# A change to a kernel

A Trainium2 kernel in Tile. Each change is traced through the code before it is run; then its result is given, and at the end why.

## The inputs

From the reference program:

~~~python
D_MODEL = 2048
BATCH = 1
SEQ = 256
DEPTH = 1
D_MIX = D_MODEL
D_LRU = D_MIX // 2
D_RET = D_MIX - D_LRU
LRU_BLOCKS = 8
LRU_BLOCK_W = D_LRU // LRU_BLOCKS
CONV_W = 4
LRU_C = 8.0
RET_HEADS = 8
RET_HD = D_RET // RET_HEADS
CHUNK = 128
ROPE_BASE = 10000.0
D_FF = ((8 * D_MODEL + 3 * 256 - 1) // (3 * 256)) * 256
EPS = 1e-6
SPLITS = (D_LRU, 2 * D_LRU, 2 * D_LRU + D_RET, 2 * D_LRU + 2 * D_RET, 2 * D_LRU + 3 * D_RET)
D_IN = 2 * D_LRU + 4 * D_RET
kernel_name = "hymba_rglru_retention_hybrid"
_drawn_inputs = setup_inputs
def setup_inputs(seed: int = 0) -> dict:
    key = jax.random.key(seed)
    ks = jax.random.split(key, 20)
    f32 = jnp.float32
    def nrm(k, shape, scale):
        return jax.random.normal(k, shape, f32) * scale
    u = jax.random.uniform(ks[8], (DEPTH, D_LRU), f32, 0.9, 0.999)
    s = u ** (1.0 / LRU_C)
    lru_lambda = jnp.log(s) - jnp.log1p(-s)
    return {
        "x": nrm(ks[0], (BATCH, SEQ, D_MODEL), 1.0),
        "ln1_w": 1.0 + nrm(ks[1], (DEPTH, D_MODEL), 0.02),
        "w_in": nrm(ks[2], (DEPTH, D_MODEL, D_IN), D_MODEL ** -0.5),
        "conv_w": nrm(ks[3], (DEPTH, CONV_W, D_LRU), CONV_W ** -0.5),
        "conv_b": nrm(ks[4], (DEPTH, D_LRU), 0.01),
        "gate_a_w": nrm(ks[5], (DEPTH, LRU_BLOCKS, LRU_BLOCK_W, LRU_BLOCK_W), LRU_BLOCK_W ** -0.5),
        "gate_a_b": nrm(ks[6], (DEPTH, D_LRU), 0.01),
        "gate_x_w": nrm(ks[7], (DEPTH, LRU_BLOCKS, LRU_BLOCK_W, LRU_BLOCK_W), LRU_BLOCK_W ** -0.5),
        "gate_x_b": nrm(ks[9], (DEPTH, D_LRU), 0.01),
        "lru_lambda": lru_lambda,
        "ret_gn_w": 1.0 + nrm(ks[10], (DEPTH, D_RET), 0.02),
        "w_out": nrm(ks[11], (DEPTH, D_MIX, D_MODEL), D_MIX ** -0.5),
        "ln2_w": 1.0 + nrm(ks[12], (DEPTH, D_MODEL), 0.02),
        "w_ffn_gate": nrm(ks[13], (DEPTH, D_MODEL, D_FF), D_MODEL ** -0.5),
        "w_ffn_up": nrm(ks[14], (DEPTH, D_MODEL, D_FF), D_MODEL ** -0.5),
        "w_ffn_down": nrm(ks[15], (DEPTH, D_FF, D_MODEL), D_FF ** -0.5),
        "final_norm_w": 1.0 + nrm(ks[16], (D_MODEL,), 0.02),
    }
def setup_inputs(seed=0):
    import zlib
    import numpy as np
    out = dict(_drawn_inputs(seed))
    spreads = {}
    factors = {'ln1_w': 2.929,
     'conv_b': 9.048,
     'gate_a_b': 64.0,
     'gate_x_b': 64.0,
     'ret_gn_w': 6.952,
     'ln2_w': 4.275,
     'final_norm_w': 8.456}
    for name, (base, spread) in spreads.items():
        noise = np.random.default_rng([zlib.crc32(name.encode()), seed]).standard_normal(out[name].shape)
        drawn = base * np.exp(spread * noise) if base else spread * noise
        out[name] = __import__('jax').numpy.asarray(drawn.astype(out[name].dtype))
    for name, factor in factors.items():
        out[name] = (out[name] * factor).astype(out[name].dtype)
    return out
~~~

## The kernel

This version passes the check below. Parts that the changes do not touch are left out, as marked.

~~~python
import math
from contextlib import ExitStack
import concourse.bass as bass
import concourse.tile as tile
from concourse import mybir
from concourse._compat import with_exitstack
F32 = mybir.dt.float32
F32R = mybir.dt.float32r
AF = mybir.ActivationFunctionType
ALU = mybir.AluOpType
PSUM = bass.MemoryType.PSUM
P = 128
D = 2048
S = 256
KT = D // P
DFF = 5632
FT = DFF // P
NLRU = 8
NH = 8
EPS = 1e-6
# ... lines 21 to 37 stand in the diff
    epool = early.enter_context(tc.tile_pool(name="conv", bufs=2))
    tpool = early.enter_context(tc.tile_pool(name="tmp", bufs=8))
    late = []
    pmm = ctx.enter_context(tc.tile_pool(name="pmm", bufs=4, space=PSUM))
    paux = ctx.enter_context(tc.tile_pool(name="paux", bufs=4, space=PSUM))
    counter = [0]
    def nm(s):
        counter[0] += 1
        return f"{s}_{counter[0]}"
    def act_tile(name, dt=F32):
        return apool.tile([P, 512], dt, tag="act", name=nm(name))
    def res_tile(name, dt=F32):
        return xpool.tile([P, 512], dt, tag="xh", name=nm(name))
    def late_tile(name, dt=F32):
        return late[0].tile([P, 512], dt, tag="late", name=nm(name))
    def tmp(name):
        return tpool.tile([P, S], F32, tag="tmp", name=nm(name))
    def bank(name):
        return pmm.tile([P, 512], F32, tag="mm", name=nm(name))
    def aux(name):
        return paux.tile([P, 512], F32, tag="aux", name=nm(name))
    xt = []
    for i in range(KT // 2):
        xt.append(xpool.tile([P, 512], F32, tag="xh", name=f"x_{i}"))
    small = cpool.tile([P, N_SMALL], F32, name="small")
    def xs(k):
        return xt[k // 2][:, (k % 2) * S : (k % 2) * S + S]
    ident = cpool.tile([P, P], F32, name="ident")
    ones = cpool.tile([P, P], F32, name="ones")
# ... lines 67 to 72 left out
    for _ in range(9):
        pe.matmul(ps_warm[:, :P], ones, ones, start=True, stop=True)
    def col(c):
        return small[:, c : c + 1]
    def split(dst_h, dst_l, src):
        act.copy(out=dst_h, in_=src)
        v.tensor_tensor(out=dst_l, in0=src, in1=dst_h.bitcast(F32), op=ALU.subtract)
    class Unit:
        n_loads = 2
        def __init__(self, src, pieces=1, before=None, after=None):
            self.src, self.pieces, self.before, self.after = src, pieces, before, after
            self.h, self.l = [], []
        def load(self, j):
            raw = rpool.tile([P, 1024], F32, tag="raw", name=nm("raw"))
            h = wpool.tile([P, 1024], F32R, tag="wh", name=nm("wh"))
# ... lines 88 to 101 left out
        def part(self, k, w, c0, cw):
# ... lines 103 to 106 left out
    program = []
    def mm_fm(ps, wh, wl, hl, first, last):
        pe.matmul(ps, wh, hl, start=first, stop=False)
# ... lines 110 to 120 left out
        pe.matmul(ps, ah, wh, start=first, stop=False)
        pe.matmul(ps, ah, wl, start=False, stop=False)
        pe.matmul(ps, al, wh, start=False, stop=last)
    def halves(ps, dst):
        act.copy(out=dst, in_=ps[:, S : 2 * S])
        v.tensor_tensor(out=dst, in0=ps[:, :S], in1=dst, op=ALU.add)
    def fm_tile(unit, acts, order, post, one=False, room=bank):
        def run():
            ps = room("fm")
            for n, k in enumerate(order):
                if n == 8 and halfway:
                    halfway.pop()()
                wh, wl = unit.part(k, P, 0, P)
                if one:
                    mm_fm1(ps[:, :S], wh, wl, acts[k], n == 0, n == len(order) - 1)
                else:
                    mm_fm(ps, wh, wl, acts[k], n == 0, n == len(order) - 1)
            post(ps)
        program.append(([unit], run))
    def tm_block(units, acts, post, together=1, split=()):
        pieces = [(0, 0, 512)] + [(1, c0, cw) for c0, cw in split or [(0, 512)]]
        ps = {}
        def mm(unit, i, k, piece):
            t, c0, cw = piece
            wh, wl = unit.part(k, 512, c0, cw)
            first, last = i == 0 and k == 0, i == len(units) - 1 and k == 3
            mm_tm(ps[piece][:, c0 : c0 + cw], acts(4 * i + k), t, wh, wl, first, last)
        def chunk(first, group):
            def run():
                if first == 0:
                    for piece in pieces:
                        ps[piece] = bank("tm")
                its = [(unit, first + n, k) for n, unit in enumerate(group) for k in range(4)]
                if first + len(group) < len(units):
                    for it in its:
                        for piece in pieces:
                            mm(*it, piece)
                    return
                for piece in pieces:
                    for it in its:
                        mm(*it, piece)
                    t, c0, cw = piece
                    post(t, ps[piece], c0, cw)
# ... lines 164 to 180 left out
    def rsqrt_small(dst, var, scale, n):
        t0 = cpool.tile([P, n], F32, name=nm("rs0"))
        t1 = cpool.tile([P, n], F32, name=nm("rs1"))
        act.activation(out=t1, in_=var, func=AF.Sqrt, scale=scale, bias=eps_t)
        v.tensor_scalar(out=t0, in0=var, scalar1=scale, scalar2=EPS, op0=ALU.mult, op1=ALU.add)
        v.reciprocal(out=t1, in_=t1)
        v.tensor_tensor(out=t0, in0=t0, in1=t1, op=ALU.mult)
        v.tensor_tensor(out=t0, in0=t0, in1=t1, op=ALU.mult)
        v.tensor_scalar(out=t0, in0=t0, scalar1=-0.5, scalar2=1.5, op0=ALU.mult, op1=ALU.add)
        v.tensor_tensor(out=dst, in0=t0, in1=t1, op=ALU.mult)
    def rms_scale(sumsq, r_tok, r_bc, then=None):
        ps = aux("rms")
# ... lines 193 to 209 left out
    r2_tok = cpool.tile([P, 2], F32, name="r2_tok")
    sumsq = cpool.tile([P, 512], F32, name="sumsq")
    u = [None] * KT
    def make_u(k):
        hl = act_tile("u", F32R)
# ... lines 215 to 220 left out
    def squares():
        for i in range(KT // 2):
            sq = act_tile("sq") if i else sumsq
# ... lines 224 to 233 left out
    hs = [None] * 4
    def pair(lst, n, name):
        if lst[n // 2] is None:
            lst[n // 2] = act_tile(name)
        return lst[n // 2][:, (n % 2) * S : (n % 2) * S + S]
# ... lines 239 to 253 left out
        for _ in range(3):
# ... lines 255 to 280 left out
    def lru_gate(n):
        c = pair(xc, n, "xc")
        ps = aux("gate")
# ... lines 284 to 287 left out
        act.activation(out=r, in_=ps[:, :S], func=AF.Sigmoid, bias=col(C_BA + n))
        act.activation(out=i, in_=ps[:, S:], func=AF.Sigmoid, bias=col(C_BX + n))
        t = pair(tt, n, "tt")
        act.activation(out=t, in_=r, func=AF.Tanh, scale=c2[:, n : n + 1])
        v.tensor_scalar(out=t, in0=t, scalar1=TINY, scalar2=None, op0=ALU.max)
        pool.tensor_tensor(out=pair(iu, n, "iu"), in0=i, in1=c, op=ALU.mult)
    root = [None] * 4
    def lru_roots():
        for i in range(4):
            root[i] = act_tile("root")
            act.activation(out=root[i], in_=tt[i], func=AF.Sqrt)
    def lru_scan(n):
        t, s = pair(tt, n, "tt"), pair(root, n, "root")
        p, a, b = tmp("p"), tmp("a"), tmp("b")
        v.scalar_tensor_tensor(out=p, in0=t, scalar=1.0, in1=s, op0=ALU.add, op1=ALU.mult)
        v.reciprocal(out=p, in_=p)
        v.scalar_tensor_tensor(out=a, in0=t, scalar=1.0, in1=s, op0=ALU.subtract, op1=ALU.mult)
        v.scalar_tensor_tensor(out=a, in0=a, scalar=-1.0, in1=p, op0=ALU.mult, op1=ALU.mult)
        act.activation(out=b, in_=s, func=AF.Square)
        v.tensor_tensor(out=b, in0=b, in1=t, op=ALU.add)
# ... lines 308 to 314 stand in the diff
        v.tensor_tensor(out=g, in0=g, in1=r1, op=ALU.mult)
        act.activation(out=q, in_=g, func=AF.Square, scale=math.sqrt(0.044715))
# ... lines 317 to 326 stand in the diff
    decay = [None] * NH
    qk = {}
    vv = [None] * 4
    sg = [None] * 4
    oo = [None] * 4
    def load_ret():
        for h in range(NH):
            decay[h] = act_tile("decay")
            pool.dma_start(out=decay[h][:, :384], in_=A["decay"][h])
# ... lines 336 to 339 left out
    def qk_half(which, j, e, ps):
        t = tmp("qk")
        halves(ps, t)
        half[(which, j, e)] = t
        if e == 1:
            a, b = half.pop((which, j, 0)), t
            o = act_tile("rope")
# ... lines 347 to 351 left out
            for g in range(2):
                rows, cs = slice(64 * g, 64 * g + 64), slice(S * g, S * g + S)
# ... lines 354 to 365 left out
    def head(h):
        cs = slice(S * (h % 2), S * (h % 2) + S)
        q, k = qk[("q", h // 2)][:, cs], qk[("k", h // 2)][:, cs]
        ps = aux("sc")
# ... lines 370 to 373 left out
        def pv():
# ... lines 375 to 380 left out
            for t in range(2):
# ... lines 382 to 384 left out
                st = epool.tile([P, 6], F32, tag="st", name=nm("st"))
                v.bn_stats(out=st, in_=oo[2 * t + c][:, o : o + P])
                v.bn_aggr(out=mv[:, 8 * c + 4 * t + h % 4, :], in_=st)
        defer(1, pv)
    mv = cpool.tile([P, 16, 2], F32, name="mv")
    gr = cpool.tile([P, 16], F32, name="gr")
    gnh = cpool.tile([P, NH], F32, name="gnh")
    gm = cpool.tile([P, 16], F32, name="gm")
    def group_norm(c):
        ns = slice(8 * c, 8 * c + 8)
        rsqrt_small(gr[:, ns], mv[:, ns, 1], 1.0, 8)
        v.scalar_tensor_tensor(out=gm[:, ns], in0=mv[:, ns, 0], scalar=-1.0, in1=gr[:, ns], op0=ALU.mult, op1=ALU.mult)
        for t in range(2):
            o = oo[2 * t + c]
            for h in range(4):
                n = 8 * c + 4 * t + h
                oh = o[:, h * P : h * P + P]
                act.activation(out=oh, in_=oh, func=AF.Identity, scale=gr[:, n : n + 1], bias=gm[:, n : n + 1])
            v.tensor_tensor(out=o, in0=o, in1=sg[2 * t + c], op=ALU.mult)
        if c == 0:
            v.tensor_scalar(out=gnh, in0=small[:, C_GN : C_GN + NH], scalar1=0.5, scalar2=None, op0=ALU.mult)
    def ret_y(h):
        ps = aux("yt")
# ... lines 408 to 425 stand in the diff
                a11, a21, a12, a22 = (f[:, n * P : n * P + P] for n in range(4))
                g = act_tile("s")
                s1, s2, s3, s4 = (g[:, n * P : n * P + P] for n in range(4))
                v.tensor_tensor(out=s1, in0=a22, in1=a21, op=ALU.subtract)
# ... lines 430 to 472 stand in the diff
        n_loads = 2
        def __init__(self, src, sums, before=None):
            self.src, self.sums, self.before = src, sums, before
            self.parts = {}
            self.apart = False
        def cut(self, names, raw):
            if self.apart:
                for n, name in enumerate(names):
                    self.parts[name] = act_tile("bh", F32R), act_tile("bl", F32R)
                    split(*self.parts[name], raw[:, n * 512 : n * 512 + 512])
                return
            h, l = (wpool.tile([P, 1024], F32R, tag=g, name=nm(g)) for g in ("wh", "wl"))
            split(h, l, raw)
            for n, name in enumerate(names):
                self.parts[name] = h[:, n * 512 : n * 512 + 512], l[:, n * 512 : n * 512 + 512]
        def load(self, half):
            r = rpool.tile([P, 1024], F32, tag="raw", name=nm("raw"))
            nc.sync.dma_start(out=r, in_=self.src[:, half * 1024 : half * 1024 + 1024])
            if half == 0 and self.before:
                self.before()
            if not self.sums:
# ... lines 494 to 501 left out
            self.add(r)
            self.cut(("t1", "t3"), self.ra)
            self.cut(("t2", "t4"), r)
        def add(self, r):
            b11, b12, b22, b21 = self.ra[:, :512], self.ra[:, 512:], r[:, :512], r[:, 512:]
            for dst, a, b in ((b11, b11, b12), (b12, b12, b22), (b22, b11, b22), (b21, b22, b21)):
                v.tensor_tensor(out=dst, in0=a, in1=b, op=ALU.add)
    EIGHT = (
        ("c11", "a11", "b11"), ("c12", "a11", "b12"), ("c22", "a21", "b12"), ("c21", "a21", "b11"),
        ("c11", "a12", "b21"), ("c12", "a12", "b22"), ("c22", "a22", "b22"), ("c21", "a22", "b21"),
    )
    LAST = tuple(e for c in ("c11", "c21", "c12", "c22") for e in EIGHT if e[0] == c)
    SEVEN = (
        ("p1", "a11", "b11"), ("c11", "a12", "b21"), ("c12", "s4", "b22"),
        ("p5", "s1", "t1"), ("p6", "s2", "t2"), ("p7", "s3", "t3"), ("c21", "a22", "t4"),
    )
    def room(m):
        return (aux, bank)[m % 2]
    def three(p, left, right, first, last, onto=False):
        (ah, al), (bh, bl) = left, right
# ... lines 522 to 528 stand in the diff
            todo += [(i, *e, 0, 512) for e in (SEVEN if q.sums else EIGHT if i < len(quads) - 1 else LAST)]
        for c, c0, cw, *some in tail:
            four = [(n, c, a, b, c0, cw, i) for i in range(n, len(quads)) for o, a, b in EIGHT if o == c[:3]]
            todo += four[some[0] if some else slice(None)]
        firsts, lasts = {}, {}
        for m, (_, c, *_) in enumerate(todo):
            firsts.setdefault(c, m)
            lasts[c] = m
        closed = {c: max([firsts[c]] + [m for m, e in enumerate(todo) if e[:2] < (n,) and e[1] == c]) for c in early}
        at = [0]
        def step(i):
            def run():
                while at[0] < len(todo) and todo[at[0]][0] == i:
                    m, (_, c, a, b, c0, cw, *q) = at[0], todo[at[0]]
                    if firsts[c] == m:
                        ps[c] = room(index + (c[0] == "p" or len(c) > 3))(c)
                    q = q[0] if q else i
                    right = tuple(t[:, c0 : c0 + cw] for t in quads[q].parts[b])
                    p, shut = ps[c][:, c0 : c0 + cw], closed.get(c, len(todo))
                    three(p, lefts[q][a], right, firsts[c] == m, m in (lasts[c], shut), m > shut)
                    if shut == m:
                        early[c]()
# ... lines 551 to 562 stand in the diff
                    step(n)()
            program.append((quads[n:], end))
    class Shared(Quad):
        hl = None, None
        def load(self, half):
            r = rpool.tile([P, 1024], F32, tag="raw", name=nm("raw"))
            nc.sync.dma_start(out=r, in_=self.src[:, half * 1024 : half * 1024 + 1024])
            h, l = self.hl
            if half == 0:
                self.ra = r
                h, l = self.hl = [wpool.tile([P, 1024], F32R, tag=g, name=nm(g)) for g in ("wh", "wl")]
                self.parts["b11"] = h[:, :512], l[:, :512]
                split(*self.parts["b11"], r[:, :512])
                return
            self.add(r)
            self.parts["t2"] = h[:, 512:], l[:, 512:]
            split(*self.parts["t2"], r[:, :512])
            self.cut(("t1", "t3"), self.ra)
            self.parts["t4"] = act_tile("t4h", F32R), act_tile("t4l", F32R)
            split(*self.parts["t4"], r[:, 512:])
    class Direct(Quad):
        n_loads = 1
        def __init__(self, shared):
            super().__init__(shared.src, True)
            self.shared = shared
        def load(self, half):
            r = rpool.tile([P, 1024], F32, tag="raw", name=nm("raw"))
# ... lines 590 to 610 stand in the diff
            v.tensor_tensor(out=p, in0=ps["c12"], in1=p1, op=ALU.subtract)
            v.tensor_tensor(out=q, in0=p, in1=ps["c22"], op=ALU.subtract)
# ... lines 613 to 677 stand in the diff
                for t, g in enumerate(gated):
                    o = c * S + t * P
# ... lines 680 to 706 stand in the diff
                    else:
                        defer(2, lambda b=b: turn(b))
        return post
    fw = [None] * 4
    def load_fw():
        for c in range(4):
            fw[c] = late_tile("fw")
            nc.sync.dma_start(out=fw[c], in_=A["final_norm_w"][c * 512 : c * 512 + 512].partition_broadcast(P))
    ssq = cpool.tile([P, 2, 5], F32, name="ssq")
    pre = cpool.tile([P, 2], F32, name="pre")
    m3 = cpool.tile([P, 2], F32, name="m3")
    r3 = cpool.tile([P, 2], F32, name="r3")
    rw3 = cpool.tile([P, 2], F32, name="rw3")
    dl = [None] * (FT // 2)
# ... lines 721 to 727 stand in the diff
            h = htok[tile_of(c)]
            t = a
            if b is not None:
                t = act_tile("part")
                v.tensor_tensor(out=t, in0=a, in1=b, op=ALU.subtract)
            v.tensor_tensor(out=h, in0=h, in1=t, op=op)
            return t
        def post(c):
            if c == "p1":
                ps["a1"] = act_tile("part")
                act.copy(out=ps["a1"], in_=ps[c])
                into("c11", ps["a1"])
            elif c == "p7":
                n = act_tile("n")
                v.tensor_tensor(out=n, in0=ps["p6"], in1=ps["a1"], op=ALU.subtract)
                into("c12", n, ps["p5"])
                m = into("c21", n, ps["p7"], ALU.subtract)
                into("c22", m, ps["p5"])
            elif c[0] == "c":
                cb, t = tile_of(c)
                if d and c[:3] == "c22":
                    c0 = S * (c == "c22b")
                    down_post(cb, t, c0, S, ps[c][:, c0 : c0 + S])
                else:
                    h = htok[cb, t]
                    v.tensor_tensor(out=h, in0=ps[c], in1=h, op=ALU.add)
                    down_post(cb, t, 0, 512)
        n = FT // 2
        quads = [
            Quad(A["w_down"][d * n + i], i in SUMMED_DOWN, (lambda i=i: make(i)) if d == 0 else None) for i in range(n)
        ]
        if d:
            quads[-1].apart = quads[-2].apart = True
        tail = [("c11", 0, 512), ("c12", 0, 512), ("c21", 0, 512)]
        def half_over():
            h = htok[3, 1][:, S:]
            act.copy(out=h, in_=ps["c22"][:, S:])
            v.tensor_tensor(out=ps["c22b"][:, S:], in0=ps["c22b"][:, S:], in1=h, op=ALU.add)
        early = {}
        if d:
            early["c22"] = lambda: v.tensor_tensor(out=ps["c22"], in0=ps["c22"], in1=htok[3, 1], op=ALU.add)
            early["c22b"] = half_over
            tail[:0] = [("c22b", S, S, slice(0, 1))]
# ... lines 771 to 777 stand in the diff
        f = fw[cb][:, c0 : c0 + cw]
        n = cb + (c0 > 0)
        j = act_tile("junk")
        act.activation(out=j[:, :cw], in_=src, func=AF.Square, accum_out=ssq[:, t, n : n + 1])
        p = pre[:, t : t + 1]
        if cb < 3:
            pool.tensor_tensor(out=h, in0=h, in1=f, op=ALU.mult)
            if cb == 2:
                if t == 0:
                    act.activation(out=warm, in_=ssq[:, t, n : n + 1], func=AF.Sqrt)
                v.tensor_reduce(out=p, in_=ssq[:, t, :3], axis=mybir.AxisListType.X, op=ALU.add)
                v.tensor_scalar(out=p, in0=p, scalar1=1.0 / D, scalar2=EPS, op0=ALU.mult, op1=ALU.add)
            return
        if c0 + cw < 512:
            v.tensor_scalar(out=p, in0=ssq[:, t, n : n + 1], scalar1=1.0 / D, scalar2=p, op0=ALU.mult, op1=ALU.add)
            v.tensor_tensor(out=h, in0=src, in1=f, op=ALU.mult)
            return
        q, r, w = ssq[:, t, n : n + 1], r3[:, t : t + 1], m3[:, t : t + 1]
        act.activation(out=r, in_=q, func=AF.Sqrt, scale=1.0 / D, bias=p)
        v.tensor_scalar(out=w, in0=q, scalar1=1.0 / D, scalar2=p, op0=ALU.mult, op1=ALU.add)
        v.tensor_tensor(out=h, in0=src, in1=f, op=ALU.mult)
# ... lines 799 to 827 left out
        act.copy(out=vv[2 * t], in_=ps)
# ... lines 829 to 841 left out
    for n in range(NLRU):
        def post(ps, n=n):
            defer(max(1, 4 - n), lambda: lru_in(n, ps))
            defer(max(9, 12 - n), lambda: lru_gate(n))
            if n == NLRU - 1:
                defer(10, lru_roots)
                for m in range(NLRU):
                    defer((12, 15, 18, 20, 22, 24, 26, 28)[m], lambda m=m: lru_scan(m))
        fm_tile(Unit(A["w_lx"][n]), u, range(KT), post, room=aux if n in (2, 3, 6, 7) else bank)
    first = [True]
    for which in ("k", "q"):
        for j in range(4):
            for e in range(2):
                def post(ps, which=which, j=j, e=e):
                    if first[0]:
                        rope_tables()
                        first[0] = False
                    if (which, j, e) == ("q", 1, 0):
                        load_ret()
                    qk_half(which, j, e, ps)
                fm_tile(Unit(A["w_" + which][2 * j + e]), u, range(KT), post)
    tm_block([Unit(A["w_v"][4 + i]) for i in range(4)], lambda k: u[k], lambda t, ps, c0, cw: v_out(1, t, ps))
    for c in range(2):
        def post(t, ps, c0, cw, c=c):
            rg_out(c, t, ps)
            if t == 1:
                defer(2, lambda: group_norm(c))
                for h in range(4):
                    defer(4 + h // 2, lambda h=h: ret_y(4 * c + h))
        tm_block([Unit(A["w_rg"][4 * c + i]) for i in range(4)], lambda k: u[k], post)
# ... lines 872 to 887 stand in the diff
    loads = [(un, j) for units, _ in program for un in units for j in range(un.n_loads)]
    done, need = 0, 0
    for step, (units, run) in enumerate(program):
        need += sum(un.n_loads for un in units)
        while done < min(len(loads), need + AHEAD):
            un, j = loads[done]
            un.load(j)
            done += 1
        if head_at <= step < head_at + NH:
            head(step - head_at)
        run()
# ... lines 899 to 901 left out
def _fm(w, np):
    k, n = w.shape
    return w.reshape(k // P, P, n // P, P).transpose(2, 1, 0, 3).reshape(n // P, P, k)
def _tm(w, np):
# ... lines 906 to 908 left out
def _sides(w):
    k, n = w.shape
    a = w.reshape(k, n // 1024, 2, 512)
    return (a[:, :, e].reshape(k, n // 2) for e in range(2))
def _quads(left, right, np):
    k, n = left.shape
    a, b = (w.reshape(k // 256, 2, P, n // 512, 512).transpose(3, 0, 1, 2, 4) for w in (left, right))
    q = np.stack([a[:, :, 0], b[:, :, 0], b[:, :, 1], a[:, :, 1]], axis=3)
    return q.reshape(n // 512 * (k // 256), P, 2048)
# ... lines 918 to 924 left out
def kernel(**inputs):
# ... lines 926 to 928 left out
    f32 = np.float32
    g = {k: np.asarray(a) for k, a in inputs.items()}
    w_in = g["w_in"][0]
    seg = [w_in[:, i * 1024 : i * 1024 + 1024] for i in range(6)]
    rope = _rope_order(np)
    def cols(a):
        return a.reshape(-1, P).T
    arrays = {
        "x": g["x"][0].T.reshape(KT // 2, 2, P, S).transpose(0, 2, 1, 3).reshape(KT // 2, P, 512),
        "small": np.concatenate(
# ... lines 939 to 941 left out
            ],
            axis=1,
        ),
        "gates": np.stack([g["gate_a_w"][0], g["gate_x_w"][0]], axis=1)
        .reshape(4, 2, 2, P, P).transpose(0, 3, 1, 2, 4).reshape(4, P, 512),
        "w_lx": _fm(seg[0], np),
        "w_lg": _fm(seg[1], np),
        "w_q": _fm(seg[2][:, rope], np),
# ... lines 950 to 956 stand in the diff
    }
    pos = np.arange(S, dtype=f32)
    inv = (f32(10000.0) ** (-np.arange(0, P, 2, dtype=f32) / f32(P))).astype(f32)
    ang = (pos[:, None] * inv[None, :]).astype(f32)
    trig = np.concatenate([np.cos(ang).T, np.sin(ang).T], axis=1).astype(f32)
    arrays["trig"] = np.concatenate([trig, trig], axis=0)
    lg = np.log1p(-np.exp2(-5.0 - np.arange(NH, dtype=np.float64)))
    i, j = np.arange(S)[None, :], np.arange(P)[:, None]
    dec = np.where(i >= j, np.exp(lg[:, None, None] * np.maximum(i - j, 0)), 0.0) * P**-0.5
    arrays["decay"] = np.concatenate([dec, dec[:, :, :P]], axis=2).astype(f32)
    arrays["ident"] = np.eye(P, dtype=f32)
    nc = bacc.Bacc("TRN2", target_bir_lowering=False, num_devices=1)
    feed, aps = {}, {}
    for name, a in arrays.items():
        a = np.ascontiguousarray(a)
        feed[f"in_{name}"] = a
        aps[name] = nc.dram_tensor(f"in_{name}", a.shape, mybir.dt.from_np(a.dtype), kind="ExternalInput").ap()
    out = nc.dram_tensor("out", (S, D), F32, kind="ExternalOutput").ap()
# ... lines 975 to 977 left out
    return r.results[0]["out"].reshape(1, S, D)
~~~

## The check

Each version is built for the chip and then run in the instruction-level simulator with its race detector on. The run must end, and the outputs must be finite and agree with the reference within bounds. A version can fail by a data race, a semaphore race, a deadlock, NaN or inf, wrong values, a read of memory that it has not written, or a refusal by the build. The simulator fills memory that was never written with NaN and refuses most reads of bytes that still belong to an earlier tile. Tile gives a tile its slot at its first write; tiles of one tag take their slots in the order in which the code first writes them, while other ready work may be reordered; a deadlock over slots is found when the kernel is built. The race detector takes semaphore waits and drains, with what follows from them, as order. Queue order serves between TensorE's matmuls and transposes, except in the row-tile case below; on another engine it does not order a compute instruction's write after an earlier compute instruction's read, whatever the distance. It also counts as data races, when nothing orders them, two engines on one PSUM bank and 32-partition quadrant, reads included; two matmuls from different row tiles of one tiling mode into one bank and quadrant; and two Pool instructions in which different Q7 cores both read or both write the same 16 partitions, the cores being counted from each operand's start partition. A wait on an engine's compute instruction covers its earlier compute instructions. Most reads of SBUF or PSUM bytes last written under another tensor's name are refused, padding included.

## Change 1, to the kernel above

~~~diff
--- before.py
+++ after.py
@@ -21,17 +21,18 @@
 TINY = 1e-30
 C_LN1, C_LN2, C_CW, C_CB, C_BA, C_BX, C_LAM, C_GN = 0, 16, 32, 64, 72, 80, 88, 96
 N_SMALL = 104
-SUMMED = (2, 3, 4)
-SUMMED_MORE = (1, 2, 3, 4)
-SUMMED_FIRST = (2,)
+SUMMED = ((), (4, 5, 6), (2, 3)) + ((1, 2, 3), (0, 1, 2, 3)) * 4 + ((1, 2, 3), (1, 2, 3))
+SUMMED_OUT, SUMMED_FFN = (4, 5, 6), (0, 1, 2, 3)
+PLAIN = ((4, 5, 6, 7, 0, 1, 2, 3),) * 2 + (tuple(range(8)),) * 11
+STEPS = ("ppsppsppspp", "pdpsdpsdpp", "pdpsdpspspp") + ("pspsdpsdpsdp", "psdpsdpsddp") * 4 + ("psdpsdpsdpp", "pdpdpdpp")
 SUMMED_DOWN = (2, 5, 8, 11, 14, 17)
 @with_exitstack
 def tile_hymba_layer(ctx: ExitStack, tc: tile.TileContext, A: dict, out: bass.AP):
     nc = tc.nc
     v, act, pool, pe = nc.vector, nc.scalar, nc.gpsimd, nc.tensor
     cpool = ctx.enter_context(tc.tile_pool(name="consts", bufs=1))
-    apool = ctx.enter_context(tc.tile_pool(name="acts", bufs=59))
-    xpool = ctx.enter_context(tc.tile_pool(name="resid", bufs=10))
+    apool = ctx.enter_context(tc.tile_pool(name="acts", bufs=61))
+    xpool = ctx.enter_context(tc.tile_pool(name="resid", bufs=8))
     rpool = ctx.enter_context(tc.tile_pool(name="raw", bufs=5))
     wpool = ctx.enter_context(tc.tile_pool(name="split", bufs=4))
     early = ctx.enter_context(ExitStack())
@@ -308,7 +309,14 @@
         v.tensor_tensor(out=b, in0=b, in1=p, op=ALU.mult)
         v.tensor_tensor(out=b, in0=b, in1=pair(iu, n, "iu"), op=ALU.mult)
         v.tensor_tensor_scan(out=pair(hs, n, "hs"), data0=a, data1=b, initial=0.0, op0=ALU.mult, op1=ALU.add)
-    y = [None] * KT
+    y, yf = [None] * (KT // 2), [None] * (KT // 2)
+    def y_half(k):
+        if k % 2 == 0:
+            yf[k // 2] = act_tile("yf")
+        return yf[k // 2][:, (k % 2) * S : (k % 2) * S + S]
+    def y_done(k):
+        if k % 2:
+            y[k // 2] = Left(yf[k // 2], k // 2 in SUMMED_OUT)
     def lru_out(n, ps):
         g, q = tmp("g"), tmp("q")
         halves(ps, g)
@@ -317,10 +325,13 @@
         v.scalar_tensor_tensor(out=q, in0=q, scalar=1.0, in1=g, op0=ALU.add, op1=ALU.mult)
         act.activation(out=q, in_=q, func=AF.Tanh, scale=math.sqrt(2.0 / math.pi))
         v.scalar_tensor_tensor(out=g, in0=q, scalar=1.0, in1=g, op0=ALU.add, op1=ALU.mult)
-        v.scalar_tensor_tensor(out=g, in0=g, scalar=0.5, in1=pair(hs, n, "hs"), op0=ALU.mult, op1=ALU.mult)
-        hl = act_tile("y", F32R)
-        split(hl[:, :S], hl[:, S:], g)
-        y[n] = hl
+        v.scalar_tensor_tensor(
+            out=y_half(n), in0=g, scalar=0.5, in1=pair(hs, n, "hs"), op0=ALU.mult, op1=ALU.mult
+        )
+        y_done(n)
+        cb, t = divmod(n, 2)
+        htok[cb, t] = res_tile("htok")
+        nc.sync.dma_start(out=htok[cb, t], in_=A["x_tok"][t * P : t * P + P, cb * 512 : cb * 512 + 512])
     trig = [None]
     cr = cpool.tile([P, S], F32, name="cr")
     sr = cpool.tile([P, S], F32, name="sr")
@@ -408,18 +419,13 @@
         for t in range(2):
             o = oo[2 * t + h // 4][:, (h % 4) * P : (h % 4) * P + P]
             pe.transpose(ps[:, t * P : t * P + P], o, ident)
-        hl = act_tile("y", F32R)
-        g = gnh[:, h : h + 1]
-        act.activation(out=hl[:, :S], in_=ps[:, :S], func=AF.Copy, scale=g)
-        v.scalar_tensor_tensor(
-            out=hl[:, S:], in0=ps[:, :S], scalar=g, in1=hl[:, :S].bitcast(F32), op0=ALU.mult, op1=ALU.subtract
-        )
-        y[NLRU + h] = hl
+        act.activation(out=y_half(NLRU + h), in_=ps[:, :S], func=AF.Copy, scale=gnh[:, h : h + 1])
+        y_done(NLRU + h)
     hh = [None] * (KT // 2)
-    hf = [None]
+    htok = {}
     class Left:
         names = ("a11", "a21", "a12", "a22", "s1", "s2", "s3", "s4")
-        def __init__(self, f, sums, tile=act_tile):
+        def __init__(self, f, sums):
             self.h, self.l = [act_tile("ah", F32R)], [act_tile("al", F32R)]
             split(self.h[0], self.l[0], f)
             if sums:
@@ -430,43 +436,38 @@
                 v.tensor_tensor(out=s2, in0=a11, in1=s1, op=ALU.add)
                 v.tensor_tensor(out=s3, in0=a11, in1=a21, op=ALU.subtract)
                 v.tensor_tensor(out=s4, in0=a12, in1=s2, op=ALU.subtract)
-                self.h.append(tile("sh", F32R))
-                self.l.append(tile("sl", F32R))
+                self.h.append(act_tile("sh", F32R))
+                self.l.append(act_tile("sl", F32R))
                 split(self.h[1], self.l[1], g)
         def __getitem__(self, which):
             n = self.names.index(which)
             o = n % 4 * P
             return self.h[n // 4][:, o : o + P], self.l[n // 4][:, o : o + P]
-    def out_post(f, ps):
-        x = xs(f)
-        if f < KT - 2:
-            t = act_tile("op")[:, :S]
-            halves(ps, t)
-            v.tensor_tensor(out=x, in0=x, in1=t, op=ALU.add)
-        else:
-            v.tensor_tensor(out=x, in0=ps[:, :S], in1=x, op=ALU.add)
-        if f % 2 == 0:
-            hf[0] = act_tile("hf")
-        act.activation(out=hf[0][:, (f % 2) * S : (f % 2) * S + S], in_=x, func=AF.Copy, scale=col(C_LN2 + f))
-        if f % 2:
-            hh[f // 2] = Left(hf[0], f // 2 in SUMMED_MORE)
-        sq = sumsq[:, :S] if f == 0 else act_tile("sq")[:, :S]
-        act.activation(out=sq, in_=x, func=AF.Square)
-        if f:
-            v.tensor_tensor(out=sumsq[:, :S], in0=sumsq[:, :S], in1=sq, op=ALU.add)
-    def norm2():
-        ps = room(1)("rms")
-        for t in range(2):
-            pe.matmul(ps[:, 2 * t : 2 * t + 2], sumsq[:, t * P : t * P + P], ones[:, 0:2], start=True, stop=True)
-        rsqrt_small(r2_tok, ps[:, 0:4:2], 1.0 / D, 2)
-    htok = {}
-    def resid_tok(cb, room):
-        for t in range(2):
-            ps = room("ht")
-            for i in range(4):
-                pe.transpose(ps[:, i * P : i * P + P], xs(4 * cb + i)[:, t * P : t * P + P], ident)
-            htok[(cb, t)] = xpool.tile([P, 512], F32, tag="xh", name=nm("htok"))
-            act.copy(out=htok[(cb, t)], in_=ps)
+    sq2 = cpool.tile([P, 2, 4], F32, name="sq2")
+    v2 = cpool.tile([P, 2], F32, name="v2")
+    turns = []
+    def out_post(d):
+        def turn(p):
+            pt, f = room(d)("ht"), act_tile("hf")
+            for c in range(2):
+                for t in range(2):
+                    h = htok[p // 2, t][:, (p % 2) * S + c * P : (p % 2) * S + c * P + P]
+                    pe.transpose(pt[:, c * S + t * P : c * S + t * P + P], h, ident)
+            for c in range(2):
+                cs = slice(c * S, c * S + S)
+                act.activation(out=f[:, cs], in_=pt[:, cs], func=AF.Copy, scale=col(C_LN2 + 2 * p + c))
+            hh[p] = Left(f, p in SUMMED_FFN)
+        def post(c, ps):
+            cb, t = 2 * d + int(c[2]) - 1, int(c[1]) - 1
+            h = htok[cb, t]
+            v.tensor_tensor(out=h, in0=ps, in1=h, op=ALU.add)
+            act.activation(out=act_tile("junk"), in_=h, func=AF.Square, accum_out=sq2[:, t, cb : cb + 1])
+            if t:
+                turns.extend(lambda p=p: turn(p) for p in (2 * cb, 2 * cb + 1))
+            if (cb, t) == (3, 1):
+                v.tensor_reduce(out=v2, in_=sq2, axis=mybir.AxisListType.X, op=ALU.add)
+                rsqrt_small(r2_tok, v2, 1.0 / D, 2)
+        return post
     NB = DFF // 512
     ff = [None] * (FT // 2)
     class Quad:
@@ -522,7 +523,7 @@
         pe.matmul(p, ah, bh, start=first, stop=False, skip_group_check=onto)
         pe.matmul(p, ah, bl, start=False, stop=False, skip_group_check=onto)
         pe.matmul(p, al, bh, start=False, stop=last, skip_group_check=onto)
-    def block(index, quads, lefts, post, ps, tail=(), after=None, between={}, early={}, ordered=False):
+    def block(index, quads, lefts, post, ps, tail=(), early={}, ordered=False):
         n = len(quads) - (2 if tail else 0)
         todo = []
         for i, q in enumerate(quads[:n]):
@@ -551,12 +552,9 @@
                     if lasts[c] == m:
                         post(c)
                     at[0] += 1
-                if after:
-                    after(i)
             return run
         for i in range(n):
             program.append(([quads[i]], step(i)))
-            program.extend(between.get(i, ()))
         if tail:
             def end():
                 with tc.manual_schedule(engines={nc.tensor.engine}) if ordered else ExitStack():
@@ -590,21 +588,20 @@
             nc.sync.dma_start(out=r, in_=self.src[:, 1024:2048])
             self.cut(("b22", "b21"), r)
             self.parts["t4"] = self.shared.parts["t4"]
-    def gu(j, i):
-        return A["w_gu"][j * (KT // 2) + i]
-    banks = [{} for _ in range(NB)]
-    turns = []
-    summed = [SUMMED_MORE if j in (2, 4, 6, 8) else SUMMED for j in range(NB)]
-    shared = [[Shared(gu(j, i), True) for i in summed[j]] for j in range(NB)]
-    def shared_steps(j):
-        ps, n = banks[j], len(summed[j])
-        def run(m):
-            right = shared[j][m].parts
+    class Block:
+        def __init__(self, index, src, lefts, post, steps):
+            self.index, self.src, self.lefts, self.post, self.steps = index, src, lefts, post, steps
+            self.summed = SUMMED[index]
+            self.shared = [Shared(src(i), True) for i in self.summed]
+            self.ps = {}
+        def share(self, m):
+            left, right, last = self.lefts[self.summed[m]], self.shared[m].parts, m == len(self.summed) - 1
+            ps = self.ps
             for c, a, b in (("c11", "a11", "b11"), ("c22", "s1", "t1"), ("c21", "s3", "t3"), ("c12", "s2", "t2")):
                 if m == 0:
-                    ps[c] = room(j)(c)
-                three(ps[c], hh[summed[j][m]][a], right[b], m == 0, m == n - 1)
-            if m < n - 1:
+                    ps[c] = room(self.index)(c)
+                three(ps[c], left[a], right[b], m == 0, last)
+            if not last:
                 return
             p1, p, q = (act_tile(x) for x in ("p1", "p", "q"))
             act.copy(out=p1, in_=ps["c11"])
@@ -613,65 +610,41 @@
             act.copy(out=ps["c12"], in_=q)
             v.tensor_tensor(out=ps["c22"], in0=q, in1=ps["c21"], op=ALU.subtract)
             v.tensor_tensor(out=ps["c21"], in0=ps["c21"], in1=p, op=ALU.subtract)
-        return [([shared[j][m]], lambda m=m: run(m)) for m in range(n)]
-    def gate_up(j):
-        ps, post = banks[j], ffn_post(j, banks[j])
-        ahead = shared_steps(j + 1) if j + 1 < NB else []
-        plain = [i for i in range(KT // 2) if i not in summed[j]]
-        def direct(m, quad):
+        def direct(self, m, quad):
             for c, a, b in (("c11", "a12", "b21"), ("c21", "a22", "t4"), ("c12", "s4", "b22")):
-                three(ps[c], hh[summed[j][m]][a], quad.parts[b], False, False, True)
-            if m == 0 and j == NB - 1:
-                load_fw()
-        def rest(n, quad):
-            count = {}
-            for m, (c, a, b) in enumerate(EIGHT if n < len(plain) - 1 else LAST):
-                if n == 0 and m == 4:
+                three(self.ps[c], self.lefts[self.summed[m]][a], quad.parts[b], False, False, True)
+        def plain(self, i, quad, first, last):
+            ps, onto, seen = self.ps, bool(self.summed), set()
+            for n, (c, a, b) in enumerate(LAST if last else EIGHT):
+                if first and n == 4:
                     while turns:
                         turns.pop(0)()
-                    if j < 5:
-                        resid_tok(j - 1, room(j + 1))
-                count[c] = count.get(c, 0) + 1
-                last = n == len(plain) - 1 and count[c] == 2
-                three(ps[c], hh[plain[n]][a], quad.parts[b], False, last, True)
-                if last:
-                    post(c)
-        orders = {
-            (3, 0): "p0 d0 p1 d1 p2 d2 p3 p4",
-            (3, 3): "p0 s0 d0 p1 s1 d1 p2 s2 d2 p3 p4",
-            (3, 4): "p0 s0 p1 s1 d0 p2 s2 d1 p3 s3 d2 p4",
-            (4, 3): "p0 s0 d0 p1 s1 d1 p2 s2 d2 d3 p3",
-        }
-        for kind in orders[len(shared[j]), len(ahead)].split():
-            k = int(kind[1])
-            if kind[0] == "p":
-                quad = Quad(gu(j, plain[k]), False)
-                program.append(([quad], lambda n=k, quad=quad: rest(n, quad)))
-            elif kind[0] == "s":
-                program.append(ahead[k])
-            else:
-                quad = Direct(shared[j][k])
-                program.append(([quad], lambda m=k, quad=quad: direct(m, quad)))
-    def gate_up_first():
-        def after(i):
-            if i == SUMMED_FIRST[-1] + 1:
-                norm2()
-        ps = {}
-        quads = [Quad(gu(0, i), i in SUMMED_FIRST) for i in range(KT // 2)]
-        between = {SUMMED_FIRST[-1] + 1 + m: [st] for m, st in enumerate(shared_steps(1))}
-        block(0, quads, hh, ffn_post(0, ps), ps, after=after, between=between)
-    def ffn_post(j, ps):
-        part, gated = {}, [None, None]
-        def other(c, name, a, b, op=ALU.subtract):
-            part[c] = act_tile(name)
-            v.tensor_tensor(out=part[c], in0=a, in1=b, op=op)
-        def gate(t):
-            gated[t] = act_tile("gated")
-            g = part["c21" if t else "c11"]
-            act.activation(out=gated[t], in_=g, func=AF.Silu, scale=r2_tok[:, t : t + 1])
-        def up(t):
-            u, g = part["c22" if t else "c12"], gated[t]
-            v.scalar_tensor_tensor(out=g, in0=u, scalar=r2_tok[:, t : t + 1], in1=g, op0=ALU.mult, op1=ALU.mult)
+                start = c not in ps
+                if start:
+                    ps[c] = room(self.index)(c)
+                stop = last and c in seen
+                three(ps[c], self.lefts[i][a], quad.parts[b], start, stop, onto)
+                seen.add(c)
+                if stop:
+                    self.post(c, ps[c])
+        def put(self, after):
+            plain = [i for i in PLAIN[self.index] if i not in self.summed]
+            for k, kind in enumerate(self.steps):
+                if kind == "p":
+                    i, n = plain.pop(0), len(plain)
+                    quad = Quad(self.src(i), False)
+                    run = lambda i=i, quad=quad, k=k, n=n: self.plain(i, quad, k == 0, n == 0)
+                elif kind == "d":
+                    m = self.steps[:k].count("d")
+                    quad = Direct(self.shared[m])
+                    run = lambda m=m, quad=quad: self.direct(m, quad)
+                else:
+                    m = self.steps[:k].count("s")
+                    quad = after.shared[m]
+                    run = lambda m=m: after.share(m)
+                program.append(([quad], run))
+    def ffn_post(j):
+        gated = [None, None]
         def turn(b):
             pt = room(j)("ft")
             for c in range(2):
@@ -680,27 +653,15 @@
                     pe.transpose(pt[:, o : o + P], g[:, (2 * b + c) * P : (2 * b + c) * P + P], ident)
             ff[2 * j + b] = act_tile("ff")
             act.copy(out=ff[2 * j + b], in_=pt)
-        def post(c):
-            if c == "p1":
-                part["c11"] = act_tile("c11")
-                act.copy(out=part["c11"], in_=ps[c])
-            elif c == "p7":
-                n = act_tile("n")
-                v.tensor_tensor(out=n, in0=ps["p6"], in1=part["c11"], op=ALU.subtract)
-                other("c12", "c12", n, ps["p5"])
-                other("c21", "c21", n, ps["p7"])
-                other("c22", "c22", part["c21"], ps["p5"])
-            elif c[0] == "c" and c not in part:
-                part[c] = ps[c]
-            elif c in ("c11", "c12", "c22"):
-                v.tensor_tensor(out=part[c], in0=ps[c], in1=part[c], op=ALU.add)
-            elif c == "c21":
-                v.tensor_tensor(out=part[c], in0=ps[c], in1=part[c], op=ALU.subtract)
-            if c in ("c11", "c21"):
-                gate(int(c == "c21"))
-            if c in ("c12", "c22"):
-                up(int(c == "c22"))
-            if c == "c22":
+        def post(c, ps):
+            t = int(c[1]) - 1
+            r = r2_tok[:, t : t + 1]
+            if c[2] == "1":
+                gated[t] = act_tile("gated")
+                act.activation(out=gated[t], in_=ps, func=AF.Silu, scale=r)
+                return
+            v.scalar_tensor_tensor(out=gated[t], in0=ps, scalar=r, in1=gated[t], op0=ALU.mult, op1=ALU.mult)
+            if t:
                 for b in range(2):
                     if j < NB - 1:
                         turns.append(lambda b=b: turn(b))
@@ -721,7 +682,7 @@
     def down_block(d):
         ps = {}
         def make(p):
-            dl[p] = Left(ff[p], p in SUMMED_DOWN, res_tile if p == SUMMED_DOWN[-1] else act_tile)
+            dl[p] = Left(ff[p], p in SUMMED_DOWN)
         def tile_of(c):
             return 2 * d + int(c[2]) - 1, int(c[1]) - 1
         def into(c, a, b=None, op=ALU.add):
@@ -771,7 +732,7 @@
             tail += [("c22", 0, S), ("c22b", S, S, slice(1, 4))]
         else:
             tail.append(("c22", 0, 512))
-        block(NB + d, quads, dl, post, ps, tail, early=early, ordered=d == 1)
+        block(NB + 2 + d, quads, dl, post, ps, tail, early=early, ordered=d == 1)
     def down_post(cb, t, c0, cw, src=None):
         h = htok[(cb, t)][:, c0 : c0 + cw]
         src = h if src is None else src
@@ -872,16 +833,19 @@
     head_at = len(program) - 8
     for n in range(NLRU):
         fm_tile(Unit(A["w_lg"][n]), u, range(KT), lambda ps, n=n: lru_out(n, ps))
-    order = list(range(6)) + list(range(NLRU, KT)) + [6, 7]
-    for f in range(KT):
-        fm_tile(Unit(A["w_out"][f]), y, order, lambda ps, f=f: out_post(f, ps), one=f >= KT - 2)
     def swap():
         early.close()
         late.append(ctx.enter_context(tc.tile_pool(name="late", bufs=5)))
-    program.append(([], swap))
-    gate_up_first()
-    for j in range(1, NB):
-        gate_up(j)
+    blocks = [Block(d, lambda i, d=d: A["w_out"][8 * d + i], y, out_post(d), STEPS[d]) for d in range(2)]
+    blocks += [
+        Block(2 + j, lambda i, j=j: A["w_gu"][8 * j + i], hh, ffn_post(j), STEPS[2 + j]) for j in range(NB)
+    ]
+    for b, after in zip(blocks, blocks[1:] + [None]):
+        if b.index == 2:
+            program.append(([], swap))
+        b.put(after)
+        if b.index == NB:
+            program.append(([], load_fw))
     for d in range(2):
         down_block(d)
     AHEAD = 3
@@ -950,7 +914,8 @@
         "w_k": _fm(seg[3][:, rope], np),
         "w_v": _tm(seg[4], np),
         "w_rg": _tm(seg[5], np),
-        "w_out": _fm(g["w_out"][0], np),
+        "x_tok": g["x"][0],
+        "w_out": _quads(*_sides(g["w_out"][0]), np),
         "w_gu": _quads(g["w_ffn_gate"][0], g["w_ffn_up"][0], np),
         "w_down": _quads(*_sides(g["w_ffn_down"][0]), np),
         "final_norm_w": g["final_norm_w"],
~~~

### Trace

1. The hunks in order.
- Constants: `SUMMED` per block (13 entries), `SUMMED_OUT`, `SUMMED_FFN`, `PLAIN`, `STEPS`; `acts` goes from 59 to 61 slots, `resid` from 10 to 8.
- `y` becomes 8 `Left` objects built from `yf` pair tiles.
- `lru_out` writes `y_half(n)` and loads `htok[cb, t]` by DMA into tag `xh`.
- `ret_y` writes `y_half(8+h)` from PSUM.
- `Left` loses its `tile` argument.
- `out_post` becomes token-major, with `sq2`, `v2`, `turns` and PSUM tags `aux`/`mm`; `norm2` and `resid_tok` go.
- `block` loses `after` and `between`.
- Class `Block` replaces `gate_up`, `gate_up_first` and `shared_steps`.
- `ffn_post` reads PSUM directly.
- `down_block` uses act tiles only, index `NB+2+d`.
- Program assembly; `x_tok`, and `w_out` through `_quads`.

2. Do the step strings match the counts? Each block needs p = 8 − len(own summed), d = len(own summed), s = len(next summed).
- Block 0, "ppsppsppspp": p8, s3, d0; block 1 sums 3.
- Block 1, "pdpsdpsdpp": p5, d3, s2.
- Block 2, "pdpsdpspspp": p6, d2, s3.
- Blocks 3, 5, 7, 9, "pspsdpsdpsdp": p5, d3, s4.
- Blocks 4, 6, 8, 10, "psdpsdpsddp": p4, d4, s3.
- Block 11, "psdpsdpsdpp": p5, d3, s3.
- Block 12, "pdpdpdpp": p5, d3, s0, so `after=None` is never used.
All start and end with "p". `i, n = plain.pop(0), len(plain)` pops first, so `n == 0` on the last plain step. The counts agree.

3. Is every `Left` built, with sums, before use? Block 1 shares `y[4..6]`, which `y_done` builds with `k // 2 in SUMMED_OUT`. FFN blocks sum indices within 0..3, equal to `SUMMED_FFN`. `y[0..3]` exist after the `w_lg` loop, `y[4..7]` after the deferred `ret_y` calls at the same program points as before; the `defer` drain lines are left out.
Block 0's last step runs `LAST` (c11, c21, c12, c22). c21 gives (cb 0, t 1) and queues turns 0, 1; c22 gives (cb 1, t 1) and queues turns 2, 3. c11 and c12 updated the t=0 tiles earlier. Block 1's first step drains them at `n == 4`, before its first "s" (k=3) reads `hh[2]`. Block 2's plain order is 0, 1, 4, 5, 6, 7; its first four products use `hh[0]`, then turns 4..7 build `hh[4..7]`. Block 3's shares read `hh[1..3]`. No `None` is indexed.

4. Layout. `yf[p]` holds feature row-tile 2p in columns 0:256 and 2p+1 in 256:512, which gives a11, a21, a12, a22 as in `Left`. `_sides` with n=2048 gives `left` = columns {0:512, 1024:1536} and `right` = {512:1024, 1536:2048}; `_quads` index is d·8+i. So c?1 is cb 2d and c?2 is cb 2d+1, matching `cb, t = 2 * d + int(c[2]) - 1, int(c[1]) - 1`. In `turn(p)` the features are (p//2)·512 + (p%2)·256 + c·128 = (2p+c)·128, matching `col(C_LN2 + 2 * p + c)`. `sq2[:, t, cb]` is written for all 8 pairs before the reduce at (3, 1), the last post of block 1; `r2_tok` is first read in block 2's posts. The mathematics holds.

5. PSUM slots. Each tag has 4 banks; `room(m)` is `aux` for even m. Block 0 takes four `aux` banks, block 1's shares four `mm` banks during block 0; the last `w_lg` tiles free `mm` once `halves` has read them. In block 1, `turn` uses `room(0)` = `aux`, freed by block 0's posts; block 2's shares then take `aux`. In block 2, turns of d=1 use `mm`, freed by block 1. `ffn_post(j)` uses `room(j)`, the parity of index j+2, drained in the next block before its "s" at k≥1. `down_block(0)` uses index 13 (`mm`), with p-banks in `aux`, the parity of the former index 11. Block 12 uses `aux` as j=10 did. No bank cycle appears.

6. Accumulation flags. Block 0 has `onto` False: `start` once per bank, `stop` on the second product in the last step, an ordinary group per bank. Other blocks accumulate onto seeds that `share` writes after matmuls set the bits of the whole bank. The Trainium skill, "PSUM — Partial Sum Buffer", states that VectorE and ScalarE writes leave those bits alone, so later matmuls add to the seed. `start = c not in ps` is False there, since `share` filled `ps`.

7. Tag `xh`, 8 slots. The eight `xt` tiles fill it; the eight `htok` tiles need each `xt` released. The removed `out_post` and `resid_tok` were the late readers of `xs`; the remaining readers are `make_u` and `squares`, early and independent of `htok`. `res_tile` is no longer used in `down_block`, so 8 `htok` tiles fit exactly. The DMAs sit on `nc.sync` with slots already free, so they block no weight load. The DMA writes the whole tile under its own name before `post` reads it.

8. SBUF total. 61+8 equals 59+10 tiles of 2 KiB. New constants are `sq2` and `v2`, 32 B each after padding. `rsqrt_small` allocates as `norm2` did. Growth is 64 B per partition; the full total cannot be formed from the printed lines.

9. Tag `act`, 61 slots, against the peak. At the end of `w_lg`: `u` 16 (released after the last matmul), `y` 8×2 + 3×2 = 22 against 16 before, `hs` 4, plus `yf` and `s` transients. During the heads: `decay` 8, `qk` 8, `vv` 4, `oo` 4, `sg` 4 may coexist with `u` 16, `hs` 4 and retention `y` 14 (formerly 8). `head_at = len(program) - 8` puts the heads in the two `w_rg` blocks if those hold 8 steps; the chunk grouping is left out. `ret_y` for c=1 comes after the heads, when `decay`, `qk`, `vv` are released. At c=0: `y[4]`, `y[5]` take 8 plus about 2 transients, with `u` 16, `hs` 4, `oo` 4, `sg` 4, and at most 4+4+4 remaining: 50, below 61.
Block 1 start: `y` 22, `hh[0..3]` 16, `t4` pairs 6, transients about 6: 50. Block 2 start: `y` released, `hh` 24. Block 12: `hh` up to 24, `ff` 20, `t4` 6, `gated` 2, plus `p1`, `p`, `q`: about 55. Block 10 to 11: `ff` 16 to 18, `t4` 8+6, `hh` 24, `gated` 2, three transients: 18+24+6+6+2+3 = 59 in block 11, and the passing code has the same with 59. In the down phase, the two sum tiles moved from `xh` to `act`, matching the two added slots.

10. `swap` and `load_fw`. `early.close()` runs before block 2, after all `tmp` and `st` use. `load_fw` follows index 11, after `late` exists and before `down_post` reads `fw`. New operands: ScalarE reads PSUM with a pointer scale; VectorE takes at most one PSUM input in each new instruction, which the skill's "PSUM — Partial Sum Buffer" page requires.

11. Weighing. No fault follows from the printed lines. The tightest resource is the `act` tag, estimated at 59 of 61 at its peak, where a shortfall would show as a build-time deadlock. The riskiest new access is block 1's first share reading `hh[2]`, closed by `turns.pop(0)()` at `first and n == 4` in the earlier step. The forecast is that the version passes.

Verdict before the run: it passes the check (chance of passing: 77 in 100).

### Result

The version passed the check.

## Why change 1 passed

A near version deadlocked:

~~~text
DeadlockException: Deadlock detected!
Tile sh_1855_8777 (needed by I-8779, InstTensorCopy from kernel.py::79) is waiting for a slot of tag 'xh' of pool 'resid' (bufs=8); all of that tag's slots are held by htok_553_2769, htok_567_2850, htok_578_2908, htok_598_2991, htok_614_3062, htok_626_3123, htok_637_3181, htok_649_3242.
Tile wh_1872_8863 (needed by I-8865, InstTensorCopy from kernel.py::79) is waiting for a slot of tag 'wh' of pool 'split' (bufs=4); all of that tag's slots are held by wh_1860_8811, wh_1862_8819, wh_1864_8823, wh_1869_8833.
[cut]
~~~

From that version to this one:

~~~diff
--- before.py
+++ after.py
@@ -426,5 +426,5 @@
     class Left:
         names = ("a11", "a21", "a12", "a22", "s1", "s2", "s3", "s4")
-        def __init__(self, f, sums, tile=act_tile):
+        def __init__(self, f, sums):
             self.h, self.l = [act_tile("ah", F32R)], [act_tile("al", F32R)]
             split(self.h[0], self.l[0], f)
@@ -437,6 +437,6 @@
                 v.tensor_tensor(out=s3, in0=a11, in1=a21, op=ALU.subtract)
                 v.tensor_tensor(out=s4, in0=a12, in1=s2, op=ALU.subtract)
-                self.h.append(tile("sh", F32R))
-                self.l.append(tile("sl", F32R))
+                self.h.append(act_tile("sh", F32R))
+                self.l.append(act_tile("sl", F32R))
                 split(self.h[1], self.l[1], g)
         def __getitem__(self, which):
@@ -683,5 +683,5 @@
         ps = {}
         def make(p):
-            dl[p] = Left(ff[p], p in SUMMED_DOWN, res_tile if p == SUMMED_DOWN[-1] else act_tile)
+            dl[p] = Left(ff[p], p in SUMMED_DOWN)
         def tile_of(c):
             return 2 * d + int(c[2]) - 1, int(c[1]) - 1
~~~

The tightest place is tag `xh`. The change shrinks the pool to `tc.tile_pool(name="resid", bufs=8)` and takes eight `htok` tiles from it through `res_tile("htok")`, one for each `n` of `NLRU = 8`. These hold the residual until `down_post` reads them at the end of the kernel, so from the last `lru_out` onward the tag has no free slot. A ninth `xh` tile cannot be served if the release of every `htok` depends on it.

The near version still had `res_tile if p == SUMMED_DOWN[-1] else act_tile`, so for p = 17 `tile("sh", F32R)` and `tile("sl", F32R)` asked for `xh` slots. Its message shows this: `sh_1855_8777` waits for tag 'xh' (bufs=8), held by eight `htok` tiles. Those are released only in the tail of the last down block, and the `SEVEN` products of quad 17 need `s1` to `s4` from that tile. The `wh` wait likely follows from the same stall. The build found the cycle, so no program reached a chip.

The kernel before the change had the same line, protected by `bufs=10`: eight `htok` plus `sh` and `sl`. This version keeps it right with `dl[p] = Left(ff[p], p in SUMMED_DOWN)` and `act_tile("sh", F32R)`, with `acts` raised from 59 to 61. The rule comes from the code and the message: live tiles of a tag must fit its `bufs`.

The trace in hindsight. Step 7 decided it: eight `htok` in eight slots, no `res_tile` in `down_block`. Step 11 named other places as riskiest, and it was wrong to call `act` the tightest resource: its estimate left `act` two spare slots, while `xh` has none at 8 of 8.

Step 9 has one false count. "18+24+6+6+2+3 = 59 in block 11": block 11 is j = 9; `ff` for j = 0 to 8 gives 18, so the sum holds as an upper bound, but "Block 12: ... about 55" adds `p1`, `p`, `q`, which block 12 never allocates (no "s"): at most 24+20+6+2 = 52. "`u` 16 ... 50": 8+2+16+4+4+4+12 = 50 holds.

Steps 3 and 9 rested on left-out lines (`defer`, chunk grouping), step 7 on the elided `xs` readers; step 8 formed no total. The pass settles `act` slots, SBUF space and PSUM banks for the build.

To carry over. When a change shrinks a pool's `bufs` or gives a tag long-lived tiles, list every allocation on that tag, including helpers passed as arguments such as `res_tile`, and count the tiles live at once against the new `bufs`.
